# A change to a kernel

A Trainium2 kernel in raw Bass. Each change is traced through the code before it is run; then its result is given, and at the end why.

## The inputs

From the reference program:

~~~python
D_MODEL = 1024
BATCH = 1
SEQ = 512
DEPTH = 2
HEAD_DIM = 128
RET_HEADS = 4
MOBA_HEADS = 4
FOX_HEADS = 8
RET_WIDTH = RET_HEADS * HEAD_DIM
MOBA_WIDTH = MOBA_HEADS * HEAD_DIM
FOX_WIDTH = FOX_HEADS * HEAD_DIM
RET_CHUNK = 128
MOBA_BLOCK = 256
MOBA_TOPK = 3
MOBA_Q_CHUNK = 32
FOX_Q_BLOCK = 128
N_REL_BUCKETS = 32
REL_MAX_DISTANCE = 128
ROPE_BASE = 10000.0
RMS_EPS = 1e-6
GN_EPS = 1e-5
NEG = -1e30
FFN_HIDDEN = ((8 * D_MODEL + 3 * 256 - 1) // (3 * 256)) * 256
N_EVEN = (DEPTH + 1) // 2
N_ODD = DEPTH // 2
EVEN_IN = 4 * RET_WIDTH + 3 * MOBA_WIDTH
ODD_IN = 3 * FOX_WIDTH + FOX_HEADS
kernel_name = "hybrid_retention_moba_fox_block"
_drawn_inputs = setup_inputs
def setup_inputs(seed: int = 0) -> dict:
    key = jax.random.key(seed)
    ks = jax.random.split(key, 15)
    f32 = jnp.float32
    def w(k, shape, fan_in):
        return jax.random.normal(k, shape, f32) * (fan_in ** -0.5)
    def gain(k, shape):
        return 1.0 + 0.05 * jax.random.normal(k, shape, f32)
    return {
        "x": jax.random.normal(ks[0], (BATCH, SEQ, D_MODEL), f32),
        "rel_bias": 0.5 * jax.random.normal(ks[1], (N_REL_BUCKETS, MOBA_HEADS), f32),
        "norm_mix_pre": gain(ks[2], (DEPTH, D_MODEL)),
        "norm_mix_post": gain(ks[3], (DEPTH, D_MODEL)),
        "norm_ffn_pre": gain(ks[4], (DEPTH, D_MODEL)),
        "norm_ffn_post": gain(ks[5], (DEPTH, D_MODEL)),
        "even_w_in": w(ks[6], (N_EVEN, D_MODEL, EVEN_IN), D_MODEL),
        "even_gn": gain(ks[7], (N_EVEN, RET_WIDTH)),
        "even_w_out": w(ks[8], (N_EVEN, RET_WIDTH + MOBA_WIDTH, D_MODEL), RET_WIDTH + MOBA_WIDTH),
        "odd_w_in": w(ks[9], (N_ODD, D_MODEL, ODD_IN), D_MODEL),
        "odd_b_forget": 2.0 + 0.5 * jax.random.normal(ks[10], (N_ODD, FOX_HEADS), f32),
        "odd_w_out": w(ks[11], (N_ODD, FOX_WIDTH, D_MODEL), FOX_WIDTH),
        "ffn_w_in": w(ks[12], (DEPTH, D_MODEL, 2 * FFN_HIDDEN), D_MODEL),
        "ffn_w_out": w(ks[13], (DEPTH, FFN_HIDDEN, D_MODEL), FFN_HIDDEN),
    }
def setup_inputs(seed=0):
    import zlib
    import numpy as np
    out = dict(_drawn_inputs(seed))
    spreads = {}
    factors = {}
    for name, (base, spread) in spreads.items():
        noise = np.random.default_rng([zlib.crc32(name.encode()), seed]).standard_normal(out[name].shape)
        drawn = base * np.exp(spread * noise) if base else spread * noise
        out[name] = __import__('jax').numpy.asarray(drawn.astype(out[name].dtype))
    for name, factor in factors.items():
        out[name] = (out[name] * factor).astype(out[name].dtype)
    return out
~~~

## The kernel

This version passes the check below. Parts that the changes do not touch are left out, as marked.

~~~python
from contextlib import ExitStack
import numpy as np
import concourse.bass as bass
from concourse import mybir
F32 = mybir.dt.float32
F32R = mybir.dt.float32r
BF16 = mybir.dt.bfloat16
ALU = mybir.AluOpType
ACT = mybir.ActivationFunctionType
AX_X = mybir.AxisListType.X
P = 128
SEQ, DIM, HEAD = 512, 1024, 128
TILES = SEQ // P
KT = DIM // P
RET, MOBA, FOX = 4, 4, 8
# ... lines 16 to 20 left out
NEG = -1e30
# ... lines 22 to 27 left out
FOX_PLACE = tuple(range(KT, KT + FOX))
MOBA_BANKS, FOX_BANKS = (1, 2, 3), (0, 2, 1, 3)
QK_BANKS = (2, 4, 6, 0)
LATE = 2 * FOX - 2
RING = 8
AHEAD = 4
CHUNK = 1024
RV0 = 0
QK0 = RV0 + 4
RG0 = QK0 + 2 * (RET + MOBA)
MV0 = RG0 + 4
OUT0 = MV0 + 4
# ... lines 40 to 54 stand in the diff
    bias_rows = nc.dram_tensor("bias_rows", [MOBA, P, DIFFS], F32, kind="Internal")
    forget_rows = nc.dram_tensor("forget_rows", [FOX, SEQ], F32, kind="Internal")
    with ExitStack() as ctx:
        def sb(name, shape, dt=F32):
            return ctx.enter_context(nc.sbuf_tensor(name, shape, dt))
        def sem(name):
            return ctx.enter_context(nc.semaphore(name))
        arena_at = (nc.sbuf_base + 31) // 32 * 32 + 32
        sb("arena", [P, 90 * 256 + 8])
        def arena(name, shape, kib, dt=F32):
            return nc.alloc_sbuf_tensor_at(name, shape, dt, offset=arena_at + kib * 1024)
        ret_qk = arena("ret_qk", [P, 2 * RET, SEQ], 0)
        moba_qk = arena("moba_qk", [P, 2 * MOBA, SEQ], 16)
        ret_v = arena("ret_v", [P, TILES, RET * HEAD], 32)
        moba_v = arena("moba_v", [P, TILES, MOBA * HEAD], 40)
        ret_gate = arena("ret_gate", [P, TILES, RET * HEAD], 48)
        decay = arena("decay", [P, RET * P + 3 * RET], 56)
        rel = arena("rel", [P, MOBA, SEQ], 64)
        gn = arena("gn", [P, RET * HEAD], 72)
        probs_t = arena("probs_t", [P, 2, TILES, SEQ], 74)
        rotary = arena("rotary", [P, 2, SEQ], 74)
        turned = arena("turned", [P, SEQ], 78)
        onehot = arena("onehot", [P, DIFFS], 80)
        bias_row = arena("bias_row", [P, DIFFS], 83)
        rel_table = arena("rel_table", [P, MOBA], 86)
        fox_qk = arena("fox_qk", [P, 2 * FOX, SEQ], 0)
# ... lines 81 to 86 stand in the diff
        h_hi = sb("h_hi", [P, KT, SEQ], F32R)
        h_lo = sb("h_lo", [P, KT, SEQ], F32R)
        raw_at = (nc.sbuf_base + 31) // 32 * 32
        w_raw = sb("w_raw", [P, RING, CHUNK])
        w_lo = nc.alloc_sbuf_tensor_at("w_lo", [P, RING, CHUNK], F32R, offset=raw_at)
        w_hi = sb("w_hi", [P, RING, CHUNK], F32R)
        gains_at = (nc.sbuf_base + 31) // 32 * 32
        gain_post = sb("gain_post", [P, DIM])
        gain_pre = sb("gain_pre", [P, DIM])
        ret_y_rows = nc.alloc_sbuf_tensor_at("ret_y_rows", [P, RET, SEQ], F32, offset=gains_at)
        masked_f = nc.alloc_sbuf_tensor_at("masked_f", [P, FOX, P], F32, offset=gains_at + 4 * DIM)
        work = sb("work", [P, 4, SEQ])
        squares = sb("squares", [P, DIM], BF16)
        ident = sb("ident", [P, P])
        masks = sb("masks", [P, 2 * P], BF16)
        half_sum, sum_post, rstd_post = (sb(n, [P, 16]) for n in ("half_sum", "sum_post", "rstd_post"))
        sum_pre, rstd_pre = sb("sum_pre", [P, 16]), sb("rstd_pre", [P, 16])
        minus_half = sb("minus_half", [P, 4])
# ... lines 105 to 111 stand in the diff
        x_landed = [sem(f"x_landed{t}") for t in range(TILES)]
        ident_landed, tables_landed = sem("ident_landed"), sem("tables_landed")
        rel_in_landed, rotary_landed = sem("rel_in_landed"), sem("rotary_landed")
        gain_pre_landed, gain_post_landed = sem("gain_pre_landed"), sem("gain_post_landed")
        half_summed, half_scaled = sem("half_summed"), sem("half_scaled")
        y_done, post_summed, post_scaled, post_rstd, x_updated = (
            sem(n) for n in ("y_done", "post_summed", "post_scaled", "post_rstd", "x_updated"))
        pre_summed, pre_rstd, normed, h_turned, h_hi_done, h_ready = (
            sem(n) for n in ("pre_summed", "pre_rstd", "normed", "h_turned", "h_hi_done", "h_ready"))
        evacuated, turned_parts = sem("evacuated"), sem("turned_parts")
        gate_done, gate_scaled, f_masked = sem("gate_done"), sem("gate_scaled"), sem("f_masked")
        moba_v_done, moba_v_read = sem("moba_v_done"), sem("moba_v_read")
        rel_rows_done, rel_copied, rel_stored, rel_landed = (
# ... lines 125 to 130 stand in the diff
            sem(n) for n in ("ret_scored", "ret_decayed", "ret_out", "ret_centred", "ret_summed",
                             "ret_rstd", "ret_normed", "ret_y"))
        scored, logits, exped, probs, probs_turned, probs_t_ready = (
            sem(n) for n in ("scored", "logits", "exped", "probs", "probs_turned", "probs_t_ready"))
        head_done, head_hi, head_ready = sem("head_done"), sem("head_hi"), sem("head_ready")
        silu_done, product_done, product_hi, product_ready = (
            sem(n) for n in ("silu_done", "product_done", "product_hi", "product_ready"))
        vec_step, act_step, pool_step = sem("vec_step"), sem("act_step"), sem("pool_step")
        stored = sem("stored")
        block = ctx.enter_context(nc.Block())
        def cols(t, n=1):
            return slice(t * P, (t + n) * P)
# ... lines 143 to 155 left out
        def _(sp):
            sp.dma_start(x[:, 0], x_tiles[0]).then_inc(x_landed[0], 16)
            sp.dma_start(x[:, 1], x_tiles[1]).then_inc(x_landed[1], 16)
            sp.dma_start(gain_pre[:], norms[0, 0].partition_broadcast(P)).then_inc(gain_pre_landed, 16)
            sp.dma_start(w_raw[:, 0], weights[0]).then_inc(raw_landed[0], 16)
            sp.dma_start(onehot[0:BUCKETS + 1, :], onehot_in).then_inc(rel_in_landed, 16)
            sp.dma_start(rel_table[0:BUCKETS + 1, :], rel_bias).then_inc(rel_in_landed, 16)
            sp.dma_start(w_raw[:, 1], weights[1]).then_inc(raw_landed[1], 16)
            sp.dma_start(x[:, 2], x_tiles[2]).then_inc(x_landed[2], 16)
            sp.dma_start(w_raw[:, 2], weights[2]).then_inc(raw_landed[2], 16)
            sp.dma_start(x[:, 3], x_tiles[3]).then_inc(x_landed[3], 16)
            sp.dma_start(w_raw[:, 3], weights[3]).then_inc(raw_landed[3], 16)
            sp.dma_start(rotary[:], rotary_in).then_inc(rotary_landed, 16)
            for i in range(AHEAD, RING):
                sp.dma_start(w_raw[:, i], weights[i]).then_inc(raw_landed[i], 16)
            groups = N_CHUNKS // RING
            with nc.sync.Fori(1, groups) as g:
                for i in range(RING):
                    sp.wait_ge(chunk_used, g * RING + (i + 1 - RING))
                    sp.dma_start(w_raw[:, i], weights[g * RING + i]).then_inc(raw_landed[i], 16)
            for c in range(groups * RING, N_CHUNKS):
                sp.wait_ge(chunk_used, c + 1 - RING)
                sp.dma_start(w_raw[:, c % RING], weights[c]).then_inc(raw_landed[c % RING], 16)
# ... lines 179 to 184 left out
        def _(pool):
            steps = [0]
            def low(c, group=0):
                pool.wait_ge(hi_done, group * RING + (c + 1))
                nc.gpsimd.tensor_tensor(w_lo[:, c % RING], w_raw[:, c % RING],
                                        w_hi[:, c % RING].bitcast(F32), ALU.subtract).then_inc(lo_done, 1)
            def lows(c0, c1):
                n = (c1 - c0) // RING
                if n > 1:
                    with nc.gpsimd.Fori(0, n) as g:
                        for i in range(RING):
                            low(c0 + i, g)
                    c0 += n * RING
                for c in range(c0, c1):
                    low(c)
            def own(ins):
                steps[0] += 1
                ins.then_inc(pool_step, 1)
                pool.wait_ge(pool_step, steps[0])
            def rstd(to, of, size, eps, done):
                own(nc.gpsimd.tensor_scalar(of, of, 1.0 / size, eps, ALU.mult, ALU.add))
                nc.gpsimd.tensor_tensor(to, of, minus_half[:, 0:of.shape[1]], ALU.pow).then_inc(done, 1)
# ... lines 207 to 216 left out
            def pre_rstds(b, t):
                q = 4 * b + t
                if b < 4:
                    pool.wait_ge(pre_summed, q + 1)
# ... lines 221 to 245 left out
            pool.wait_ge(lo_done, 2)
            low(2)
            pre_rstds(0, 3)
            pool.wait_ge(normed, 4)
            low(3)
            lows(AHEAD, OUT0 + 3)
            pool.wait_ge(tables_landed, 16 * 4)
            for t in range(TILES):
                pool.wait_ge(gate_done, t + 1)
                nc.gpsimd.tensor_tensor(ret_gate[:, t, :], ret_gate[:, t, :], gn[:], ALU.mult).then_inc(gate_scaled, 1)
            for h in range(RET):
                pool.wait_ge(ret_summed, TILES * (h + 1))
                rstd(gn_rstd[:, 4 * h:4 * h + 4], gn_sum[:, 4 * h:4 * h + 4], HEAD, GN_EPS, ret_rstd)
                y = ret_y_rows[:, h, :].rearrange("p (t d) -> p t d", d=HEAD)
                pool.wait_ge(ret_normed, h + 1)
# ... lines 261 to 274 stand in the diff
            lows(at, N_CHUNKS)
            boundary(4)
        @block.scalar
        def _(act):
            steps = [0]
            def own(ins):
                steps[0] += 1
                ins.then_inc(act_step, 1)
                act.wait_ge(act_step, steps[0])
            def high(c, group=0):
                act.wait_ge(raw_landed[c % RING], group * 16 + 16 * (c // RING + 1))
                nc.scalar.activation(w_hi[:, c % RING], w_raw[:, c % RING], ACT.Copy).then_inc(hi_done, 1)
            def highs(c0, c1):
                n = (c1 - c0) // RING
                if n > 1:
                    with nc.scalar.Fori(0, n) as g:
                        for i in range(RING):
                            high(c0 + i, g)
                    c0 += n * RING
                for c in range(c0, c1):
                    high(c)
            def half_squares(b):
                for t in range(TILES):
                    q = 4 * (b - 1) + t
                    if t == 0:
                        act.wait_ge(chunk_used, HALF[b])
                        act.wait_ge(pre_summed, 4 * b)
# ... lines 302 to 305 left out
            def sum_post_squares(b, t):
# ... lines 307 to 309 left out
                else:
                    act.wait_ge(chunk_used, AFTER[b])
                if b == 4:
                    act.wait_ge(post_summed, q)
                else:
                    act.wait_ge(pre_summed, 4 * b + t)
# ... lines 316 to 319 left out
            def sum_pre_squares(b, t):
# ... lines 321 to 327 left out
                elif t:
                    act.wait_ge(pre_summed, q)
                nc.scalar.activation(squares[:], x[:, t], ACT.Square,
                                     accum_out=sum_pre[:, q:q + 1]).then_inc(pre_summed, 1)
# ... lines 332 to 336 left out
            def boundary(b):
# ... lines 338 to 362 left out
                if b == 1:
                    act.wait_ge(normed, 4 * b + 4)
                    act.dma_start(gain_pre[:], norms[b + 1, 0].partition_broadcast(P)).then_inc(gain_pre_landed, 16)
                if 0 < b < 4:
                    act.wait_ge(x_updated, 4 * b)
                    act.dma_start(gain_post[:], norms[b, 1].partition_broadcast(P)).then_inc(gain_post_landed, 16)
            def head_high(hd):
                act.wait_ge(head_done, hd + 1)
                nc.scalar.activation(h_hi[:, hd % KT, :], ps[:, 5 + 2 * (hd % 2), :], ACT.Copy).then_inc(head_hi, 1)
            def attention(heads, unit0, places, banks, also={}):
                n_units = TILES * heads
                for n in range(n_units + 7):
                    if n < n_units:
                        u, i = unit0 + n, QUERY_ORDER[n % TILES]
                        held = ps[:, banks[n % len(banks)], 0:(i + 1) * P]
# ... lines 378 to 396 left out
            def ffn(c0, tile0):
                def pair(p, gate_bank, group=0, step=0):
                    at = group * step
# ... lines 400 to 402 left out
                    act.wait_ge(chunk_used, group * RING + (c + 2))
                    if tile0 + p >= 2:
                        act.wait_ge(product_done, at + (tile0 + p - 1))
                    nc.scalar.activation(work[:, p % 2, :], ps[:, gate_bank, :], ACT.Silu).then_inc(silu_done, 1)
                    act.wait_ge(product_done, at + (tile0 + p + 1))
                    nc.scalar.activation(prod_hi[:, at + p, :] if step else prod_hi[:, p, :],
                                         work[:, 2 + p % 2, :], ACT.Copy).then_inc(product_hi, 1)
# ... lines 410 to 416 left out
            act.dma_start(ident[:], ident_in).then_inc(ident_landed, 16)
            sum_pre_squares(0, 0)
            sum_pre_squares(0, 1)
            high(0)
            turned_high(0, 0)
            high(1)
            turned_high(0, 1)
            sum_pre_squares(0, 2)
            high(2)
            sum_pre_squares(0, 3)
            high(3)
            turned_high(0, 2)
            turned_high(0, 3)
# ... lines 430 to 436 stand in the diff
            highs(12, RG0)
            act.wait_ge(rel_stored, 16)
            act.dma_start(rel[:], bass.AP(bias_rows, P - 1, [[DIFFS - 1, P], [P * DIFFS, MOBA], [1, SEQ]])).then_inc(rel_landed, 16)
            highs(RG0, OUT0 + 3)
            act.wait_ge(chunk_used, MV0)
            for t in range(TILES):
                nc.scalar.activation(ret_gate[:, t, :], ps[:, t, :], ACT.Silu).then_inc(gate_done, 1)
            high(OUT0 + 3)
# ... lines 445 to 452 left out
            def copy_moba_v(t):
                if t < TILES - 1:
                    act.wait_ge(moba_v_done, t + 1)
                else:
                    act.wait_ge(chunk_used, OUT0)
# ... lines 458 to 465 left out
            act.wait_ge(tables_landed, 16 * 4)
# ... lines 467 to 475 left out
            def load_gains():
                act.wait_ge(head_done, RET_PLACE[-1] + 1)
                act.dma_start(gain_post[:], norms[0, 1].partition_broadcast(P)).then_inc(gain_post_landed, 16)
                act.dma_start(gain_pre[:], norms[1, 0].partition_broadcast(P)).then_inc(gain_pre_landed, 16)
# ... lines 480 to 483 left out
            highs(OUT0 + 4, FIN0 + AHEAD - 1)
            half_squares(1)
            high(FIN0 + AHEAD - 1)
            boundary(1)
            ffn(FIN0, 0)
# ... lines 489 to 506 stand in the diff
            act.dma_start(gain_pre[:], norms[3, 0].partition_broadcast(P)).then_inc(gain_pre_landed, 16)
            highs(OUT1 + 6, FIN1 + AHEAD - 1)
            half_squares(3)
            high(FIN1 + AHEAD - 1)
            boundary(3)
            ffn(FIN1, FT)
            highs(FOUT1 + AHEAD + 2, HALF[4] + 6)
            half_squares(4)
            highs(HALF[4] + 6, N_CHUNKS)
            boundary(4)
            act.wait_ge(x_updated, 17)
            act.dma_start(out_tiles[TILES - 1][:, SEQ:DIM], x[:, TILES - 1, SEQ:DIM]).then_inc(stored, 16)
        @block.vector
        def _(vec):
            steps = [0]
            def own(ins):
                steps[0] += 1
                ins.then_inc(vec_step, 1)
                vec.wait_ge(vec_step, steps[0])
            def half_scale(b):
                for t in range(TILES):
# ... lines 528 to 530 left out
                    nc.vector.tensor_tensor(ps[:, 2 * t, :], ps[:, 2 * t, :], gain_post[:, 0:SEQ],
                                            ALU.mult).then_inc(half_scaled, 1)
            def post_scale(b, t):
                q = 4 * (b - 1) + t
                vec.wait_ge(post_summed, q + 1)
                nc.vector.tensor_tensor(ps[:, 2 * t + 1, :], ps[:, 2 * t + 1, :], gain_post[:, SEQ:DIM],
                                        ALU.mult).then_inc(post_scaled, 1)
            def post(b, t):
                q = 4 * (b - 1) + t
                post_scale(b, t)
                vec.wait_ge(half_scaled, q + 1)
                vec.wait_ge(post_scaled, q + 1)
                vec.wait_ge(post_rstd, q + 1)
                nc.vector.scalar_tensor_tensor(
                    out=x[:, t], in0=ps[:, 2 * t:2 * t + 2, :].rearrange("p a s -> p (a s)"),
# ... lines 546 to 557 stand in the diff
                    op0=ALU.mult, op1=ALU.mult).then_inc(normed, 1)
            def turned_low(b, t):
                vec.wait_ge(h_hi_done, 4 * b + t + 1)
                nc.vector.tensor_tensor(
                    h_lo[:, :, cols(t)], ps[:, 2 * t:2 * t + 2, :].rearrange("p a (k s) -> p (a k) s", s=P),
                    h_hi[:, :, cols(t)].bitcast(F32), ALU.subtract).then_inc(h_ready, 1)
# ... lines 564 to 591 left out
            def evacuate(to, bank, scale=None):
# ... lines 593 to 596 left out
                ins.then_inc(evacuated, 1)
            def head_low(hd):
                vec.wait_ge(head_hi, hd + 1)
                nc.vector.tensor_tensor(h_lo[:, hd % KT, :], ps[:, 5 + 2 * (hd % 2), :],
                                        h_hi[:, hd % KT, :].bitcast(F32), ALU.subtract).then_inc(head_ready, 1)
            def attention(heads, unit0, places, banks, table, also={}):
                n_units = TILES * heads
                for n in range(n_units + 8):
                    if n < n_units:
                        u, h, i = unit0 + n, n // TILES, QUERY_ORDER[n % TILES]
                        held = ps[:, banks[n % len(banks)], 0:(i + 1) * P]
                        vec.wait_ge(scored, u + 1)
                        if unit0 and i == 1:
                            held = held.rearrange("p (b k) -> p b k", k=P)
# ... lines 611 to 615 left out
                    if 0 <= m < n_units:
# ... lines 617 to 621 left out
                        nc.vector.tensor_scalar(work[:, m % 4, 0:(i + 1) * P],
                                                ps[:, banks[m % len(banks)], 0:(i + 1) * P],
                                                row_rec[:, u:u + 1], None, ALU.mult).then_inc(probs, 1)
# ... lines 625 to 629 left out
            def ffn(c0, tile0):
                def pair(p, up_bank, group=0, step=0):
                    at = group * step
                    vec.wait_ge(silu_done, at + (tile0 + p + 1))
                    if tile0 + p >= 2:
                        vec.wait_ge(product_ready, at + (tile0 + p - 1))
                    nc.vector.tensor_tensor(work[:, 2 + p % 2, :], work[:, p % 2, :], ps[:, up_bank, :],
                                            ALU.mult).then_inc(product_done, 1)
                    vec.wait_ge(product_hi, at + (tile0 + p + 1))
                    tile = at + p if step else p
                    nc.vector.tensor_tensor(prod_lo[:, tile, :], work[:, 2 + p % 2, :],
                                            prod_hi[:, tile, :].bitcast(F32), ALU.subtract).then_inc(product_ready, 1)
# ... lines 642 to 649 left out
            vec.wait_ge(hi_done, 2)
            vec.wait_ge(lo_done, 1)
            nc.vector.tensor_tensor(w_lo[:, 1], w_raw[:, 1], w_hi[:, 1].bitcast(F32), ALU.subtract).then_inc(lo_done, 1)
# ... lines 653 to 660 left out
            vec.wait_ge(chunk_used, QK0)
# ... lines 662 to 664 left out
            for i in range(2 * RET):
                vec.wait_ge(chunk_used, QK0 + i + 1)
                to, bank = ret_qk[:, i, :], ps[:, 2 * (i % 4) + 1, :]
                nc.vector.tensor_tensor(to, bank, rotary[:, 0, :], ALU.mult).then_inc(turned_parts, 1)
                if i:
                    vec.wait_ge(evacuated, TILES + i)
                nc.vector.tensor_tensor(turned[0:64, :], ps[64:128, 2 * (i % 4) + 1, :], rotary[64:128, 1, :],
                                        ALU.mult).then_inc(turned_parts, 1)
                nc.vector.tensor_tensor(turned[64:128, :], ps[0:64, 2 * (i % 4) + 1, :], rotary[0:64, 1, :],
                                        ALU.mult).then_inc(turned_parts, 1)
                vec.wait_ge(turned_parts, 3 * (i + 1))
                nc.vector.tensor_tensor(to, to, turned[:], ALU.add).then_inc(evacuated, 1)
            for i in range(2 * MOBA):
                vec.wait_ge(chunk_used, QK0 + 2 * RET + i + 1)
                evacuate(moba_qk[:, i, :], 2 * (i % 4) + 1, SCALE if i < MOBA else None)
            vec.wait_ge(tables_landed, 16 * 4)
# ... lines 681 to 683 left out
            def decays(h):
# ... lines 685 to 687 left out
                nc.vector.tensor_tensor(ret_probs(h).rearrange("p (t q) -> p t q", q=P),
                                        ps[:, 1 - h % 2, :].rearrange("p (t q) -> p t q", q=P),
                                        by_tile_table(h), ALU.mult).then_inc(ret_decayed, 1)
            def states(h):
                to, kv, chunk = ret_states(h), ps[:, 3, :], float(np.exp(P * log_g[h]))
# ... lines 693 to 695 left out
                nc.vector.tensor_copy(to[:, cols(0)], kv[:, cols(0)]).then_inc(ret_first, 1)
                vec.wait_ge(ret_first, h + 1)
                nc.vector.scalar_tensor_tensor(out=to[:, cols(1)], in0=to[:, cols(0)], scalar=chunk, in1=kv[:, cols(1)],
                                               op0=ALU.mult, op1=ALU.add).then_inc(ret_second, 1)
                vec.wait_ge(ret_second, h + 1)
                nc.vector.scalar_tensor_tensor(out=to[:, cols(2)], in0=to[:, cols(1)], scalar=chunk, in1=kv[:, cols(2)],
                                               op0=ALU.mult, op1=ALU.add).then_inc(ret_state, 1)
            def by_tile(row):
                return row.rearrange("p (t d) -> p t d", d=HEAD)
            def centre(h):
# ... lines 706 to 709 left out
                nc.vector.scalar_tensor_tensor(
                    out=by_tile(ret_y_rows[:, h, :]), in0=bank, scalar=ret_column(1, h),
                    in1=mean.unsqueeze(2).to_broadcast([P, TILES, HEAD]),
                    op0=ALU.mult, op1=ALU.subtract).then_inc(ret_centred, 1)
            def norm(h):
# ... lines 715 to 717 left out
                nc.vector.tensor_tensor(
                    y, y, gn_rstd[:, 4 * h:4 * h + 4].unsqueeze(2).to_broadcast([P, TILES, HEAD]),
                    ALU.mult).then_inc(ret_normed, 1)
# ... lines 721 to 732 left out
            norm(1)
            attention(MOBA, 0, MOBA_PLACE, MOBA_BANKS, lambda h, i: rel[:, h, (TILES - 1 - i) * P:SEQ],
                      {0: lambda: norm(2), 1: lambda: centre(3), 3: lambda: norm(3),
                       5: lambda: head_low(RET_PLACE[0]), 6: lambda: head_low(RET_PLACE[1]),
                       12: lambda: head_low(RET_PLACE[2]), 16: lambda: head_low(RET_PLACE[3])})
# ... lines 738 to 769 stand in the diff
                    return masked_f[:, h, :]
                if i == 1:
                    return minus_f[:, h, 1:6:4, :]
# ... lines 773 to 779 stand in the diff
            for t in range(TILES - 1):
                post(4, t)
            post_scale(4, TILES - 1)
            vec.wait_ge(half_scaled, 16)
            vec.wait_ge(post_scaled, 16)
            vec.wait_ge(post_rstd, 16)
            for half in range(2):
                at = slice(half * SEQ, (half + 1) * SEQ)
                nc.vector.scalar_tensor_tensor(
                    out=x[:, TILES - 1, at], in0=ps[:, 6 + half, :], scalar=rstd_post[:, 15:16],
                    in1=x[:, TILES - 1, at], op0=ALU.mult, op1=ALU.add).then_inc(x_updated, 1)
        @block.tensor
        def _(pe):
            mm = nc.tensor.matmul
# ... lines 794 to 797 left out
            def column_chunk(c, bank, at=slice(0, SEQ)):
                for k in range(KT):
                    last = exact(ps[:, bank, at], [w[:, c % RING, cols(k)] for w in (w_hi, w_lo)],
                                 [h[:, k, at] for h in (h_hi, h_lo)], k == 0, k == KT - 1)
                return last
            def row_chunk(c, k0, n_k, banks, tiles=range(TILES), source=(h_hi, h_lo), done=None, kks=(0, 1)):
                for kk in kks:
                    k = k0 + kk
                    for t in tiles:
                        last = exact(ps[:, banks[t], :], [s[:, k, cols(t)] for s in source],
                                     [w[:, c % RING, kk * SEQ:(kk + 1) * SEQ] for w in (w_hi, w_lo)],
                                     k == 0, k == n_k - 1)
# ... lines 810 to 820 stand in the diff
                pe.wait_ge(h_ready, 4 * b + 2)
                n = AHEAD - 1 if b else AHEAD
                for i in range(n):
                    if i == (1 if b else AHEAD - 1):
# ... lines 825 to 827 left out
                    pe.wait_ge(lo_done, c0 + i + 1)
                    column_chunk(c0 + i, i, slice(0, SEQ // 2))
                pe.wait_ge(h_ready, 4 * b + 4)
                for i in range(n):
                    column_chunk(c0 + i, i, slice(SEQ // 2, SEQ)).then_inc(chunk_used, 1)
                for i in range(n, AHEAD):
                    pe.wait_ge(lo_done, c0 + i + 1)
                    column_chunk(c0 + i, i).then_inc(chunk_used, 1)
            def first_rows(b, c0):
                def block(i, t):
                    pe.wait_ge(h_ready, 4 * b + t + 1)
                    pe.wait_ge(lo_done, c0 + i + 1)
                    last = row_chunk(c0 + i, 2 * i, KT, halves[0], (t,))
                    if t == TILES - 1:
                        last.then_inc(chunk_used, 1)
# ... lines 843 to 852 left out
            def rows(c0, n, n_k, banks, source=(h_hi, h_lo), ready=None, k0=0):
                for i in range(n):
                    if ready is not None:
                        ready(k0 + 2 * i + 1)
                    pe.wait_ge(lo_done, c0 + i + 1)
                    row_chunk(c0 + i, k0 + 2 * i, n_k, banks, source=source).then_inc(chunk_used, 1)
            def last_rows(b, k0, n_k, banks, source=(h_hi, h_lo)):
                c0 = AFTER[b] - 4
                for t in range(TILES):
                    for i in range(4):
                        if t == 0:
                            pe.wait_ge(lo_done, c0 + i + 1)
# ... lines 865 to 867 left out
                        if t == TILES - 1:
                            last.then_inc(chunk_used, 1)
# ... lines 870 to 872 left out
            def filler(heads, unit0, c0):
                end = unit0 + TILES * heads
                def part(*blocks):
                    for t, kk in blocks:
                        if t == 0 and kk == 0:
                            pe.wait_ge(lo_done, c0 + 1)
# ... lines 879 to 886 left out
            def project_out(b, c0, head0):
                def ready(k):
                    pe.wait_ge(head_ready, head0 + k + 1)
                row_chunk(c0, 0, KT, halves[0], (3,)).then_inc(chunk_used, 1)
                rows(c0 + 1, 3, KT, halves[0], ready=ready, k0=2)
                last_rows(b, 0, KT, halves[1])
            def ffn(b, c_in, c_out, tile0):
                first_columns(b)
                with nc.tensor.Fori(0, (2 * FT - AHEAD) // RING) as g:
                    for i in range(RING):
                        p = (AHEAD + i) // 2
                        pe.wait_ge(product_done, g * 4 + (tile0 + p - 1 + i % 2))
                        pe.wait_ge(lo_done, g * RING + (c_in + AHEAD + i + 1))
                        column_chunk((c_in + AHEAD + i) % RING, 2 * (i % 4) + 1).then_inc(chunk_used, 1)
# ... lines 901 to 906 left out
            def attention(heads, unit0, places, banks, q, k, v, masked, also={}, part=None):
                n_units = TILES * heads
                for n in range(n_units + 6 if part != 0 else TILES):
                    if n < n_units and (n >= TILES or part != 1):
                        u, h, i = unit0 + n, n // TILES, QUERY_ORDER[n % TILES]
                        bank = banks[n % len(banks)]
                        if masked and n % TILES == 0:
                            pe.wait_ge(evacuated, qk_first + FOX + h + 1)
# ... lines 915 to 934 left out
                    if 0 <= m < n_units:
# ... lines 936 to 943 left out
                        for j in range(i + 1):
                            at = (j + 1) % 3 if masked and i == 2 else j
# ... lines 946 to 997 left out
            pe.wait_ge(evacuated, TILES + RG0 - QK0)
            def moba_values(t):
                if t >= 2:
                    pe.wait_ge(moba_v_read, t - 1)
                for i in range(4):
                    if t == 0:
                        pe.wait_ge(lo_done, MV0 + i + 1)
# ... lines 1005 to 1007 left out
            def last_moba_values(i):
                row_chunk(MV0 + i, 2 * i, KT, [0] * TILES, (TILES - 1,)).then_inc(chunk_used, 1)
# ... lines 1010 to 1078 left out
            def fill_values(*parts):
                for i in parts:
# ... lines 1081 to 1085 left out
                       **filler(MOBA, 0, OUT0)})
            project_out(1, OUT0, 0)
            ffn(1, FIN0, FOUT0, 0)
            first = 2 * (RET + MOBA) + TILES
            qk_first = first + 2 * TILES
# ... lines 1091 to 1105 stand in the diff
                    column_chunk(QK1 + i, qk_bank(i)).then_inc(chunk_used, 1)
            queries_and_keys(0, LATE)
            def late_key(n, part):
                c = QK1 + LATE + n
                pe.wait_ge(lo_done, c + 1)
                for k in (2 * part, 2 * part + 1):
                    last = exact(ps[:, qk_bank(LATE + n), :], [w[:, c % RING, cols(k)] for w in (w_hi, w_lo)],
                                 [h[:, k, :] for h in (h_hi, h_lo)], k == 0, k == KT - 1)
                if part == 3:
                    last.then_inc(chunk_used, 1)
            def fox(part):
                attention(FOX, TILES * MOBA, FOX_PLACE, FOX_BANKS, fox_qk[:, 0:FOX], fox_qk[:, FOX:2 * FOX], fox_v, True,
# ... lines 1118 to 1126 left out
def constants():
    f32 = np.float32
    ident = np.eye(P, dtype=f32)
    mask = np.where(np.arange(P)[None, :] > np.arange(P)[:, None], NEG, 0.0)
    gap = np.arange(P)[None, :] - np.arange(P)[:, None]
    log_g = np.log1p(-(2.0 ** (-5.0 - np.arange(RET))))
    row = np.arange(P)[:, None]
# ... lines 1134 to 1151 left out
def column_chunks(w):
    n = w.shape[1] // P
    return w.reshape(KT, P, n, P).transpose(2, 1, 0, 3).reshape(n, P, KT * P)
def row_chunks(w):
    k, n = w.shape[0] // (2 * P), w.shape[1] // SEQ
    return w.reshape(k, 2, P, n, SEQ).transpose(3, 0, 2, 1, 4).reshape(n * k, P, 2 * SEQ)
def mixed_rows(w):
    order = np.argsort(RET_PLACE + MOBA_PLACE)
    return w.reshape(RET + MOBA, HEAD, DIM)[order].reshape(DIM, DIM)
def ffn_chunks(w_in, w_out):
    both = np.stack([column_chunks(w_in[:, :HIDDEN]), column_chunks(w_in[:, HIDDEN:])], axis=1)
    return [both.reshape(2 * FT, P, CHUNK), row_chunks(w_out)]
def kernel(x, rel_bias, norm_mix_pre, norm_mix_post, norm_ffn_pre, norm_ffn_post, even_w_in, even_gn,
           even_w_out, odd_w_in, odd_b_forget, odd_w_out, ffn_w_in, ffn_w_out):
    import concourse.bacc as bacc
    from concourse.bass_utils import run_bass_kernel_spmd
    import ml_dtypes
    a = np.asarray
    even, odd = a(even_w_in)[0], a(odd_w_in)[0]
# ... lines 1171 to 1182 stand in the diff
    assert stream.shape == (N_CHUNKS, P, CHUNK)
    pre = [a(norm_mix_pre)[0], a(norm_ffn_pre)[0], a(norm_mix_pre)[1], a(norm_ffn_pre)[1]]
    post = [a(norm_mix_post)[0], a(norm_ffn_post)[0], a(norm_mix_post)[1], a(norm_ffn_post)[1]]
    ident, mask, decay, rotary, onehot = constants()
# ... lines 1187 to 1196 stand in the diff
        "rotary_in": rotary,
        "onehot_in": onehot,
    }
    nc = bacc.Bacc("TRN2", target_bir_lowering=False, num_devices=1, dynamic_dma_scratch_size=1024)
    arrays = {n: np.ascontiguousarray(v) for n, v in arrays.items()}
    args = {n: nc.dram_tensor(n, v.shape, mybir.dt.from_np(v.dtype), kind="ExternalInput").ap()
            for n, v in arrays.items()}
    out = nc.dram_tensor("out", (SEQ, DIM), F32, kind="ExternalOutput").ap()
    build(nc, **args, out=out)
    result = run_bass_kernel_spmd(nc, [arrays], core_ids=[0])
    return result.results[0]["out"].reshape(1, SEQ, DIM)
~~~

## The check

Each version is built for the chip and then run in the instruction-level simulator with its race detector on. The run must end, and the outputs must be finite and agree with the reference within bounds. A version can fail by a data race, a semaphore race, a deadlock, NaN or inf, wrong values, a read of memory that it has not written, or a refusal by the build. The simulator fills memory that was never written with NaN and refuses most reads of bytes that still belong to an earlier tile.

## Change 1, to the kernel above

~~~diff
--- before.py
+++ after.py
@@ -40,15 +40,14 @@
 FIN0 = OUT0 + 8
 FOUT0 = FIN0 + 2 * FT
 V1 = FOUT0 + FT
-GATE1 = V1 + 8
-QK1 = GATE1 + 1
+QK1 = V1 + 8
 OUT1 = QK1 + 2 * FOX
 FIN1 = OUT1 + 8
 FOUT1 = FIN1 + 2 * FT
 N_CHUNKS = FOUT1 + FT
 AFTER = [RV0, FIN0, V1, FIN1, N_CHUNKS]
 HALF = [None, AFTER[1] - 4, AFTER[2] - FT // 2, AFTER[3] - 4, AFTER[4] - FT // 2]
-def build(nc, x_in, weights, norms, gn_gain, rel_bias, forget_bias, ident_in, mask_in, decay_in,
+def build(nc, x_in, weights, gate_rows, norms, gn_gain, rel_bias, forget_bias, ident_in, mask_in, decay_in,
           rotary_in, onehot_in, out):
     x_tiles = x_in.rearrange("(t p) d -> t p d", p=P)
     out_tiles = out.rearrange("(t p) d -> t p d", p=P)
@@ -81,6 +80,9 @@
         fox_v = arena("fox_v", [P, TILES, FOX * HEAD], 32)
         minus_f = arena("minus_f", [P, FOX, 6, P], 48)
         gate_work = arena("gate_work", [P, 5, SEQ], 78)
+        gate_x = arena("gate_x", [P, TILES, DIM], 16)
+        gate_w = [arena("gate_w_a", [P, 4, DIM], 0), arena("gate_w_b", [P, 3, DIM], 60)]
+        gate_w_last = arena("gate_w_last", [P, DIM], 74)
         prod_hi = arena("prod_hi", [P, FT, SEQ], 0, F32R)
         prod_lo = arena("prod_lo", [P, FT, SEQ], 44, F32R)
         x = sb("x", [P, TILES, DIM])
@@ -105,7 +107,8 @@
         gn_mean, gn_sum, gn_rstd = (sb(n, [P, 4 * RET]) for n in ("gn_mean", "gn_sum", "gn_rstd"))
         units = TILES * (MOBA + FOX)
         minus_max, row_sum, row_rec = (sb(n, [P, units]) for n in ("minus_max", "row_sum", "row_rec"))
-        forget_b = sb("forget_b", [P, 1])
+        forget_b = sb("forget_b", [P, 2])
+        gate_z = sb("gate_z", [P, TILES * FOX])
         ps = ctx.enter_context(nc.psum_tensor("ps", [P, 8, SEQ], F32))
         raw_landed = [sem(f"raw_landed{i}") for i in range(RING)]
         hi_done, lo_done, chunk_used = sem("hi_done"), sem("lo_done"), sem("chunk_used")
@@ -125,6 +128,8 @@
             sem(n) for n in ("rel_rows_done", "rel_copied", "rel_stored", "rel_landed"))
         forget_logit, forget_log, f_ready, f_stored, f_landed = (
             sem(n) for n in ("forget_logit", "forget_log", "f_ready", "f_stored", "f_landed"))
+        gate_w_landed = [sem(f"gate_w_landed{n}") for n in range(3)]
+        gate_dots, gate_turned = sem("gate_dots"), sem("gate_turned")
         ret_k_turned, ret_k_scaled, ret_kv, ret_first, ret_second, ret_state = (
             sem(n) for n in ("ret_k_turned", "ret_k_scaled", "ret_kv", "ret_first", "ret_second", "ret_state"))
         ret_scored, ret_decayed, ret_out, ret_centred, ret_summed, ret_rstd, ret_normed, ret_y = (
@@ -261,14 +266,6 @@
                 nc.gpsimd.tensor_tensor(y, y, ret_gate[:, :, h * HEAD:(h + 1) * HEAD], ALU.mult).then_inc(ret_y, 1)
             at = OUT0 + 3
             for b in range(1, 4):
-                if b == 3:
-                    lows(at, GATE1)
-                    parts = w_hi[:, GATE1 % RING, :].rearrange("p (k m) -> p k m", m=P)
-                    raw = w_raw[:, GATE1 % RING, :].rearrange("p (k m) -> p k m", m=P)
-                    pool.wait_ge(hi_done, GATE1 + 1)
-                    nc.gpsimd.tensor_tensor(parts[:, :, 32:32 + FOX], raw[:, :, 0:FOX],
-                                            parts[:, :, 0:FOX].bitcast(F32), ALU.subtract).then_inc(lo_done, 1)
-                    at = GATE1 + 1
                 lows(at, AFTER[b] + AHEAD - 1)
                 boundary(b)
                 at = AFTER[b] + AHEAD
@@ -430,7 +427,7 @@
             act.dma_start(decay[:], decay_in).then_inc(tables_landed, 16)
             act.dma_start(gn[:], gn_gain.partition_broadcast(P)).then_inc(tables_landed, 16)
             act.dma_start(masks[:], mask_in).then_inc(tables_landed, 16)
-            act.dma_start(forget_b[0:FOX, :], forget_bias).then_inc(tables_landed, 16)
+            act.dma_start(forget_b[0:4, :], forget_bias).then_inc(tables_landed, 16)
             highs(AHEAD, 12)
             act.wait_ge(rel_copied, 1)
             act.dma_start(bias_rows.ap(), bias_row[0:MOBA, :].unsqueeze(1).to_broadcast([MOBA, P, DIFFS])).then_inc(rel_stored, 16)
@@ -489,18 +486,31 @@
             highs(FOUT0 + AHEAD + 2, HALF[2] + 6)
             half_squares(2)
             highs(HALF[2] + 6, V1 + AHEAD)
+            act.wait_ge(chunk_used, AFTER[2] - 4)
+            act.dma_start(gate_w[0][:], gate_rows[0:4].partition_broadcast(P)).then_inc(gate_w_landed[0], 16)
+            act.dma_start(gate_w[1][:], gate_rows[4:7].partition_broadcast(P)).then_inc(gate_w_landed[1], 16)
             boundary(2)
-            highs(V1 + AHEAD, GATE1 + 7)
-            act.wait_ge(forget_logit, 1)
-            own(nc.scalar.activation(gate_work[0:FOX, 3, :], gate_work[0:FOX, 2, :], ACT.Exp))
-            nc.scalar.activation(gate_work[0:FOX, 2, :], gate_work[0:FOX, 3, :], ACT.Ln, bias=1.0).then_inc(forget_log, 1)
-            high(GATE1 + 7)
-            act.wait_ge(f_ready, 1)
-            act.dma_start(forget_rows.ap(), gate_work[0:FOX, 4, :]).then_inc(f_stored, 16)
-            act.wait_ge(f_stored, 16)
-            act.dma_start(minus_f[:, :, 1:5, :].rearrange("p h b k -> p h (b k)"),
-                          forget_rows.ap().partition_broadcast(P)).then_inc(f_landed, 16)
-            highs(GATE1 + 8, OUT1 + 5)
+            act.dma_start(gate_w_last[:], gate_rows[7].partition_broadcast(P)).then_inc(gate_w_landed[2], 16)
+            def gate_log(g):
+                act.wait_ge(forget_logit, g + 1)
+                own(nc.scalar.activation(gate_work[0:4, 3, :], gate_work[0:4, 2, :], ACT.Exp))
+                nc.scalar.activation(gate_work[0:4, 2, :], gate_work[0:4, 3, :], ACT.Ln, bias=1.0).then_inc(forget_log, 1)
+            def spread_rows(g):
+                heads = slice(4 * g, 4 * g + 4)
+                act.wait_ge(f_ready, g + 1)
+                act.dma_start(forget_rows[heads, :], gate_work[0:4, 4, :]).then_inc(f_stored, 16)
+                act.wait_ge(f_stored, 16 * (g + 1))
+                act.dma_start(minus_f[:, heads, 1:5, :].rearrange("p h b k -> p h (b k)"),
+                              forget_rows[heads, :].partition_broadcast(P)).then_inc(f_landed, 16)
+            highs(V1 + AHEAD, QK1 + 8)
+            gate_log(0)
+            high(QK1 + 8)
+            spread_rows(0)
+            highs(QK1 + 9, QK1 + 18)
+            gate_log(1)
+            high(QK1 + 18)
+            spread_rows(1)
+            highs(QK1 + 19, OUT1 + 5)
             act.wait_ge(pre_summed, 12)
             own(nc.scalar.activation(squares[:, 0:1], minus_half[:, 0:1], ACT.Exp))
             attention(FOX, TILES * MOBA, FOX_PLACE, FOX_BANKS, {5: lambda: high(OUT1 + 5)})
@@ -546,12 +556,12 @@
                     scalar=rstd_post[:, q:q + 1], in1=x[:, t], op0=ALU.mult, op1=ALU.add).then_inc(x_updated, 1)
             def pre(b, t):
                 q = 4 * b + t
-                row = work[:, 2 * (t % 2):2 * (t % 2) + 2, :].rearrange("p a s -> p (a s)")
+                row = gate_x[:, t] if b == 2 else work[:, 2 * (t % 2):2 * (t % 2) + 2, :].rearrange("p a s -> p (a s)")
                 vec.wait_ge(gain_pre_landed, 16 * (b + 1))
                 vec.wait_ge(pre_rstd, q + 1)
                 if b:
                     vec.wait_ge(x_updated, q - 3)
-                if t >= 2:
+                if t >= 2 and b != 2:
                     vec.wait_ge(h_turned, q - 1)
                 nc.vector.scalar_tensor_tensor(
                     out=row, in0=x[:, t], scalar=rstd_pre[:, q:q + 1], in1=gain_pre[:],
@@ -738,32 +748,68 @@
             boundary(1)
             ffn(FIN0, 0)
             boundary(2)
-            for half in range(2):
+            def dots(g, d0, d1):
+                for d in range(d0, d1):
+                    t, h = d // 4, d % 4
+                    n = 16 * g + d
+                    vec.wait_ge(gate_w_landed[g + (h == 3) if g else 0], 16)
+                    vec.wait_ge(normed, 4 * 2 + t + 1)
+                    if n:
+                        vec.wait_ge(gate_dots, n)
+                    else:
+                        vec.wait_ge(pre_summed, 4 * 2 + 4)
+                    held = gate_w_last[:] if g and h == 3 else gate_w[g][:, h, :]
+                    nc.vector.tensor_tensor_reduce(squares[:], gate_x[:, t, :], held, 1.0, 0.0, ALU.mult, ALU.add,
+                                                   gate_z[:, n:n + 1]).then_inc(gate_dots, 1)
+            z, low, neg, one, minus_total = (gate_work[0:4, n, :] for n in range(5))
+            def gate_logit(g):
+                vec.wait_ge(gate_turned, g + 1)
+                own(nc.vector.tensor_scalar(z, ps[0:4, 1 + 2 * g, :], forget_b[0:4, g:g + 1], None, ALU.add))
+                own(nc.vector.tensor_scalar(low, z, 0.0, None, ALU.min))
+                nc.vector.scalar_tensor_tensor(out=neg, in0=low, scalar=2.0, in1=z, op0=ALU.mult,
+                                               op1=ALU.subtract).then_inc(forget_logit, 1)
+            def gate_scan(g):
+                vec.wait_ge(forget_log, g + 1)
+                own(nc.vector.tensor_tensor(z, neg, low, ALU.subtract))
+                own(nc.vector.memset(one, 1.0))
+                if g:
+                    vec.wait_ge(f_stored, 16)
+                nc.vector.tensor_tensor_scan(minus_total, one, z, 0.0, ALU.mult, ALU.add).then_inc(f_ready, 1)
+            def copy_v(half):
                 vec.wait_ge(chunk_used, V1 + 4 * half + 4)
                 for t in range(TILES):
                     evacuate(fox_v[:, t, half * SEQ:(half + 1) * SEQ], 2 * t + half)
-            z, low, neg, one, minus_total = (gate_work[0:FOX, n, :] for n in range(5))
-            vec.wait_ge(chunk_used, GATE1 + 1)
-            own(nc.vector.tensor_scalar(z, ps[0:FOX, 0, :], forget_b[0:FOX, :], None, ALU.add))
-            own(nc.vector.tensor_copy(low, ps[32:32 + FOX, 0, :]))
-            own(nc.vector.tensor_tensor(z, z, low, ALU.add))
-            own(nc.vector.tensor_scalar(low, z, 0.0, None, ALU.min))
-            nc.vector.scalar_tensor_tensor(out=neg, in0=low, scalar=2.0, in1=z, op0=ALU.mult,
-                                           op1=ALU.subtract).then_inc(forget_logit, 1)
-            vec.wait_ge(forget_log, 1)
-            own(nc.vector.tensor_tensor(z, neg, low, ALU.subtract))
-            own(nc.vector.memset(one, 1.0))
-            nc.vector.tensor_tensor_scan(minus_total, one, z, 0.0, ALU.mult, ALU.add).then_inc(f_ready, 1)
             def copy_qk(i):
                 vec.wait_ge(chunk_used, QK1 + i + 1)
                 evacuate(fox_qk[:, i, :], qk_bank(i), SCALE if i < FOX else None)
-            for i in range(LATE - 4):
+            mask = masks[:, P:2 * P].unsqueeze(1).to_broadcast([P, 4, P])
+            def add_masks(g):
+                vec.wait_ge(f_landed, 16 * (g + 1))
+                heads = slice(4 * g, 4 * g + 4)
+                for j, to in enumerate((masked_f[:, heads], minus_f[:, heads, 5, :], minus_f[:, heads, 0, :],
+                                        minus_f[:, heads, 4, :])):
+                    nc.vector.tensor_tensor(to, minus_f[:, heads, 1 + j, :], mask, ALU.add).then_inc(f_masked, 1)
+            dots(0, 0, 6)
+            copy_v(0)
+            dots(0, 6, 16)
+            copy_v(1)
+            copy_qk(0)
+            gate_logit(0)
+            dots(1, 0, 2)
+            copy_qk(1)
+            gate_scan(0)
+            dots(1, 2, 4)
+            for i in range(2, 8):
                 copy_qk(i)
-            vec.wait_ge(f_landed, 16)
-            mask = masks[:, P:2 * P].unsqueeze(1).to_broadcast([P, FOX, P])
-            for j, to in enumerate((masked_f[:], minus_f[:, :, 5, :], minus_f[:, :, 0, :], minus_f[:, :, 4, :])):
-                nc.vector.tensor_tensor(to, minus_f[:, :, 1 + j, :], mask, ALU.add).then_inc(f_masked, 1)
-                copy_qk(LATE - 4 + j)
+                dots(1, 2 * i, 2 * i + 2)
+            copy_qk(8)
+            copy_qk(9)
+            gate_logit(1)
+            add_masks(0)
+            copy_qk(10)
+            gate_scan(1)
+            for i in range(11, LATE):
+                copy_qk(i)
             vec.wait_ge(f_masked, 4)
             def log_forget(h, i):
                 if i == 0:
@@ -773,7 +819,8 @@
                 first = 0 if i == 2 else 1
                 return minus_f[:, h, first:first + i + 1, :].rearrange("p b k -> p (b k)")
             attention(FOX, TILES * MOBA, FOX_PLACE, FOX_BANKS, log_forget,
-                      {6: lambda: copy_qk(LATE), 9: lambda: copy_qk(LATE + 1)})
+                      {6: lambda: copy_qk(LATE), 9: lambda: copy_qk(LATE + 1), 11: lambda: add_masks(1),
+                       15: lambda: vec.wait_ge(f_masked, 8)})
             boundary(3)
             ffn(FIN1, FT)
             half_scale(4)
@@ -810,11 +857,13 @@
                         if done is not None and k == n_k - 1 and t < TILES - 1:
                             last.then_inc(done, 1)
                 return last
+            def rows_of(b, t, k):
+                return gate_x[:, t, cols(k)] if b == 2 else work[:, 2 * (t % 2) + k // 4, cols(k % 4)]
             def turn(b, t):
                 pe.wait_ge(normed, 4 * b + t + 1)
                 for k in range(KT):
                     last = nc.tensor.transpose(ps[:, 2 * t + k // 4, cols(k % 4)],
-                                               work[:, 2 * (t % 2) + k // 4, cols(k % 4)], ident[:])
+                                               rows_of(b, t, k), ident[:])
                 last.then_inc(h_turned, 1)
             def first_columns(b):
                 c0 = AFTER[b]
@@ -1091,15 +1140,17 @@
             first_rows(2, V1)
             rows(V1 + 4, 4, KT, halves[1])
             pe.wait_ge(evacuated, first + TILES)
-            pe.wait_ge(lo_done, GATE1 + 1)
-            for k in range(KT):
-                mm(ps[:, 0, :], w_hi[:, GATE1 % RING, cols(k)], h_hi[:, k, :], start=k == 0, stop=False)
-                last = mm(ps[:, 0, :], w_hi[:, GATE1 % RING, cols(k)], h_lo[:, k, :], start=False, stop=k == KT - 1)
-            last.then_inc(chunk_used, 1)
+            def turn_logits(g):
+                pe.wait_ge(gate_dots, 16 * (g + 1))
+                pe.wait_ge(evacuated, qk_first)
+                for t in range(TILES):
+                    n = 16 * g + 4 * t
+                    last = nc.tensor.transpose(ps[0:4, 1 + 2 * g, cols(t)], gate_z[:, n:n + 4], ident[:])
+                last.then_inc(gate_turned, 1)
             def queries_and_keys(i0, i1):
                 for i in range(i0, i1):
-                    if i == 3:
-                        pe.wait_ge(forget_logit, 1)
+                    if i in (1, 10):
+                        turn_logits(i // 10)
                     if i >= 4:
                         pe.wait_ge(evacuated, qk_first + i - 3)
                     pe.wait_ge(lo_done, QK1 + i + 1)
@@ -1171,12 +1222,11 @@
     ffn_in, ffn_out = a(ffn_w_in), a(ffn_w_out)
     rw, mw, fw = RET * HEAD, MOBA * HEAD, FOX * HEAD
     q_and_k = np.concatenate([even[:, :2 * rw], even[:, 4 * rw:4 * rw + 2 * mw]], axis=1)
-    gate = np.concatenate([odd[:, 3 * fw:], np.zeros((DIM, P - FOX), np.float32)], axis=1)
     stream = np.concatenate([
         row_chunks(even[:, 2 * rw:3 * rw]), column_chunks(q_and_k), row_chunks(even[:, 3 * rw:4 * rw]),
         row_chunks(even[:, 4 * rw + 2 * mw:]), row_chunks(mixed_rows(a(even_w_out)[0])),
         *ffn_chunks(ffn_in[0], ffn_out[0]),
-        row_chunks(odd[:, 2 * fw:3 * fw]), column_chunks(gate), column_chunks(odd[:, :2 * fw]),
+        row_chunks(odd[:, 2 * fw:3 * fw]), column_chunks(odd[:, :2 * fw]),
         row_chunks(a(odd_w_out)[0]),
         *ffn_chunks(ffn_in[1], ffn_out[1]),
     ])
@@ -1187,10 +1237,11 @@
     arrays = {
         "x_in": a(x)[0],
         "weights": stream,
+        "gate_rows": odd[:, 3 * fw:].T,
         "norms": np.stack([np.stack(pre), np.stack(post)], axis=1),
         "gn_gain": a(even_gn)[0],
         "rel_bias": np.concatenate([a(rel_bias), np.ones((1, MOBA), np.float32)]),
-        "forget_bias": a(odd_b_forget)[0][:, None],
+        "forget_bias": a(odd_b_forget)[0].reshape(2, 4).T,
         "ident_in": ident,
         "mask_in": np.concatenate([ident, mask], axis=1).astype(ml_dtypes.bfloat16),
         "decay_in": decay,
~~~

### Trace

1. Hunks in diff order.
 - Constants: GATE1 is gone, and QK1 = V1 + 8. `build` gains `gate_rows`.
 - Arena: `gate_x` at 16, `gate_w_a` at 0, `gate_w_b` at 60 and `gate_w_last` at 74 KiB.
 - Small tensors: `forget_b` is [P,2], `gate_z` is [P,32].
 - Semaphores: three `gate_w_landed`, `gate_dots`, `gate_turned`.
 - Pool: the special low for GATE1 is removed.
 - Scalar: three weight DMAs; forget work in two groups of four heads.
 - Vector: `pre(2,t)` writes `gate_x`; dot products write `squares` and `gate_z`; masks come in two groups.
 - Tensor: `rows_of`; `turn_logits` into banks 1 and 3; the gate matmul is removed.
 - Host: stream without the gate chunk, `gate_rows`, bias as (4,2).

2. Stream count. FT = 22. OUT0 = 28, FIN0 = 36, FOUT0 = 80, V1 = 102, QK1 = 110, OUT1 = 126, FIN1 = 134, FOUT1 = 178, N_CHUNKS = 200. The loader runs groups 1 to 24, and its tail range(200, 200) is empty. Pool `lows(106, 137)` makes three loop trips plus seven. Slots come from c % RING, so a shift by one chunk changes no relation between engines.

3. Space in bytes. Arena 92192, x 16384, h 32768, weights 65536, gains 8192, work 8192, squares 2048, ident and masks 1024. Small tensors are about 1112 and `gate_z` 128, giving about 227576. The partition has 229376; less 1024 for the declared DMA scratch that is 228352. Some 700 bytes remain after padding, and growth is about 132 bytes. It fits.

4. Do the early weight DMAs hit products still being read? `act.wait_ge(chunk_used, AFTER[2] - 4)` leaves four row chunks. Eleven chunks form the second half, so these use product tiles 14 to 21: `prod_hi` 28–44 KiB and `prod_lo` 72–88. `gate_w_a` covers 0–16 and `gate_w_b` 60–72, both outside. `gate_w_last`, 74–78, lies inside, but it is issued after `boundary(2)`, whose last square sum waits for `chunk_used` AFTER[2].

5. `gate_x[:, 3]` is 28–32 KiB, which is `prod_hi` tiles 14 and 15. `pre(2,3)` waits for `x_updated` 8; that update needs the post sum of tile 3, taken after all chunks. Tiles 0 to 2 lie at 16–28, already finished by the tensor queue. Dropping the `h_turned` wait is sound because each tile has its own row.

6. `squares` is now written by two engines. The first dot waits for `pre_summed` 12, so the activations of boundary 2 are over. Later dots wait for `gate_dots` n, which orders successive writes. The next activation on `squares` comes after `gate_log(1)`: `forget_logit` 2, `gate_turned` 2, `gate_dots` 32. Ordered.

7. Dots: n = 16g + 4t + h. The semaphore index is 0 for g = 0, 1 for g = 1 with h < 3, and 2 for h = 3. Group 1 covers 0–2, 2–4, then 4–16 for i = 2 to 7, so 32 in all. Each [128,4] slice turns into [4,128] at `cols(t)`, so row h is head 4g + h. `forget_b[0:4, g:g+1]` holds bias 4g + h, since the host does reshape(2,4).T. Values agree.

8. Overwrites by `fox_qk`. `copy_qk(0)` writes 0–2 KiB, head 0 of `gate_w_a`; its last reader is dot 12, already waited for by dot 13. Dot 16 waits for `gate_dots` 16 before `copy_qk(1)`. `copy_qk(8)` and `(9)` write 16–20, `gate_x[:, 0]`, whose last dot is n = 19. `copy_qk(10)` follows `gate_logit(1)`, so all 32 dots are complete. The transposes that read `gate_x` precede `h_hi_done`, which the vector queue waited on.

9. PSUM. Banks 1 and 3 held values; `turn_logits` waits `evacuated >= qk_first`, so all eight copies are out. Query banks are 2, 4, 6 and 0, so no projection touches 1 or 3. Does fox scoring overwrite bank 3 before `gate_logit(1)` reads it? Its first unit takes bank 0, also the bank of projection 11, whose `copy_qk(11)` follows the completed logit reads. The waits at lines 915 to 934 are not printed; bank 0 reuse already depends on that copy. The removed `i == 3` wait guarded the old logits in bank 0, which no longer exist.

10. Deadlock. Projection 0 needs the first value copies. `turn_logits(0)` needs 16 dots and the value copies, and `copy_qk(0)` needs only projection 0. ACT's high of QK1+17 needs `chunk_used` QK1+10, reached by i = 9, before the second turn. That turn needs 32 dots, and vector issues them once `copy_qk(7)` is through. `gate_log(1)` then gets its logits; `high(QK1 + 18)` needs i = 10. `add_masks(0)` waits for DMA 0, issued earlier. No cycle.

11. Shared DMA semaphores. The Trainium skill warns in its DMA page that two transfers in flight on one semaphore let a wait pass early. The second `f_landed` DMA needs `f_ready` 2, which vector gives after waiting `f_landed` 16. The second store also follows `f_stored` 16. Only one is in flight.

12. `gate_work` reuse. `gate_scan(1)` waits `f_stored` 16 before rewriting row 4. ACT rewrites row 3 after `forget_logit` 2, behind scan 0 on vector. `probs_t` covers 74–90, but no exponential of fox attention starts before ACT has waited `f_stored` 32.

13. Masks. `minus_f` heads 4–7 occupy 60–72, over `gate_w_b`; that DMA needs `f_ready` 2, after dot 31. Head 4 starts at unit 16; hook 11 adds its masks and hook 15 waits `f_masked` 8. `masked_f` lies on `gain_pre`, already read by `pre(2)`.

14. Legality of the dot product. Inputs are fp32 in SBUF, output is bf16 scratch, the accumulator is fp32. The vector page gives fp32 internal compute; the Trainium skill does not say how the builder judges a bf16 scratch output here.

15. Weighing: no fault found. The riskiest new access is `gate_x` laid over live products and later keys, closed by `x_updated` 8 and `gate_dots` 32. The remaining doubt is the builder's view of the reduction and unprinted bank waits. The forecast is a pass.

Verdict before the run: it passes the check (chance of passing: 82 in 100).

### Result

The version passed the check. It also gave the right result on a Trainium2 chip.

## Why change 1 passed

A near version failed with a semaphore race:

~~~text
SemaphoreRace: DVE (I-2064) waits for semaphore $150 gate_w_landed >= 16, which can be met by Activation (I-1075) (incremented it to 16) and also by Activation (I-1112) (incremented it to 48): on hardware the wait may pass after either.
~~~

From that version to this one:

~~~diff
--- before.py
+++ after.py
@@ -129,5 +129,6 @@
         forget_logit, forget_log, f_ready, f_stored, f_landed = (
             sem(n) for n in ("forget_logit", "forget_log", "f_ready", "f_stored", "f_landed"))
-        gate_w_landed, gate_dots, gate_turned = sem("gate_w_landed"), sem("gate_dots"), sem("gate_turned")
+        gate_w_landed = [sem(f"gate_w_landed{n}") for n in range(3)]
+        gate_dots, gate_turned = sem("gate_dots"), sem("gate_turned")
         ret_k_turned, ret_k_scaled, ret_kv, ret_first, ret_second, ret_state = (
             sem(n) for n in ("ret_k_turned", "ret_k_scaled", "ret_kv", "ret_first", "ret_second", "ret_state"))
@@ -487,8 +488,8 @@
             highs(HALF[2] + 6, V1 + AHEAD)
             act.wait_ge(chunk_used, AFTER[2] - 4)
-            act.dma_start(gate_w[0][:], gate_rows[0:4].partition_broadcast(P)).then_inc(gate_w_landed, 16)
-            act.dma_start(gate_w[1][:], gate_rows[4:7].partition_broadcast(P)).then_inc(gate_w_landed, 16)
+            act.dma_start(gate_w[0][:], gate_rows[0:4].partition_broadcast(P)).then_inc(gate_w_landed[0], 16)
+            act.dma_start(gate_w[1][:], gate_rows[4:7].partition_broadcast(P)).then_inc(gate_w_landed[1], 16)
             boundary(2)
-            act.dma_start(gate_w_last[:], gate_rows[7].partition_broadcast(P)).then_inc(gate_w_landed, 16)
+            act.dma_start(gate_w_last[:], gate_rows[7].partition_broadcast(P)).then_inc(gate_w_landed[2], 16)
             def gate_log(g):
                 act.wait_ge(forget_logit, g + 1)
@@ -752,5 +753,5 @@
                     t, h = d // 4, d % 4
                     n = 16 * g + d
-                    vec.wait_ge(gate_w_landed, 48 if g else 16)
+                    vec.wait_ge(gate_w_landed[g + (h == 3) if g else 0], 16)
                     vec.wait_ge(normed, 4 * 2 + t + 1)
                     if n:
~~~

The change lets DVE read DMA-loaded gate weights, so it must know which transfer has landed. ACT starts `gate_w[0]` and `gate_w[1]` with no wait between them, and `gate_w_last` after `boundary(2)`.

Each has its own semaphore here. `vec.wait_ge(gate_w_landed[g + (h == 3) if g else 0], 16)` picks 0 for group 0, 1 for heads 4 to 6 and 2 for head 7. Each semaphore receives one DMA's 16, so the value 16 has one meaning.

The near version counted all three on one semaphore and waited for `48 if g else 16`. Its message says that the wait for 16 could be met by I-1075 (to 16) or by I-1112 (to 48). By the value these are likely the first and third transfers; the message prints no operands. That is the checker's rule.

The DMA page gives the chip's reason: engines finish independently, so with two DMAs in flight on one semaphore the early increments of the later can fill the count before the earlier has landed. On the printed lines the second transfer could do that to the first; no run shows it. The wait for 48 needs all three full increments, so by that arithmetic the 16 is the unsafe one.

The overlays hold as well: `gate_x[:, 3]` waits for `x_updated` 8, and the keys that overwrite `gate_x` follow the dots.

The trace in hindsight. The forecast was right. 

Steps 4 to 8 decided it, by closing the overlays and the dot order. Step 7 recounts the landing indices correctly, but only as an addressing fact. Step 11 applies the shared-semaphore rule to `f_landed` and `f_stored` alone and never asks it of the three weight transfers, the place where the near version broke.

Step 9 rested on the unprinted `qk_bank` and the left-out attention waits, and step 4 on a left-out condition before `act.wait_ge(chunk_used, AFTER[b])`. The result settles step 14's doubt about the bf16 scratch output for the build, and the bank 3 doubt for the runs made.

To carry over. When a change adds several DMAs that can be in flight together and a consumer waits for each part separately, check that each awaited value can come from one transfer only. A shared count with an intermediate threshold does not say which of several transfers in flight together landed.
